# A change to a kernel

A Trainium2 kernel in raw Bass. Each change is traced through the code before it is run; then its result is given, and at the end why.

## The inputs

From the reference program:

~~~python
D_MODEL = 1024
BATCH = 1
SEQ = 256
DEPTH = 2
HEAD_DIM = 64
A_HEADS = 8
B_HEADS = 4
C_HEADS = 4
A_WIDTH = A_HEADS * HEAD_DIM
B_WIDTH = B_HEADS * HEAD_DIM
C_WIDTH = C_HEADS * HEAD_DIM
MIX_WIDTH = A_WIDTH + B_WIDTH + C_WIDTH
MOBA_BLOCK = 256
MOBA_TOPK = 3
MOBA_QCHUNK = 128
RET_CHUNK = 256
MLSTM_CHUNK = 128
PAD_MULT = 256
CONV_K = 4
RMS_EPS = 1e-6
HEAD_NORM_EPS = 1e-5
ROPE_BASE = 10000.0
SPLIT_SIZES = [A_WIDTH] * 4 + [B_WIDTH] * 4 + [C_WIDTH] * 5 + [C_HEADS, C_HEADS]
N_IN = sum(SPLIT_SIZES)
DEPTH_2 = 1
GRID_W = 64
D_MIX = D_MODEL
N_Q_HEADS = 8
N_KV_HEADS = 2
GQA_GROUP = N_Q_HEADS // N_KV_HEADS
ATTN_W = N_Q_HEADS * HEAD_DIM
KV_W = N_KV_HEADS * HEAD_DIM
LRU_W = D_MIX - ATTN_W
LRU_BLOCKS = 8
LRU_BW = LRU_W // LRU_BLOCKS
LRU_C = 8.0
CONV_W = 4
CONV_PAD_L = 2
ROPE_THETA = 10000.0
ROPE_HALF = HEAD_DIM // 2
Q_BLOCK = 128
N_EXPERTS = 32
TOP_K = 4
D_FF = D_MODEL
SWIGLU_ALPHA = 1.702
SWIGLU_LIMIT = 7.0
MOE_BLOCK = 256
NORM_EPS = 1e-5
def setup_inputs(seed=0):
    out = dict(first_inputs(seed))
    for name, value in second_inputs(seed + 1).items():
        if name != "x":
            out[name + "_2"] = value
    return out
def setup_inputs(seed=0):
    import zlib
    import numpy as np
    out = dict(_drawn_inputs(seed))
    spreads = {}
    factors = {'b_gate_2': 8.0, 'b_up_2': 24.172, 'b_down_2': 8.0}
    for name, (base, spread) in spreads.items():
        noise = np.random.default_rng([zlib.crc32(name.encode()), seed]).standard_normal(out[name].shape)
        drawn = base * np.exp(spread * noise) if base else spread * noise
        out[name] = __import__('jax').numpy.asarray(drawn.astype(out[name].dtype))
    for name, factor in factors.items():
        out[name] = (out[name] * factor).astype(out[name].dtype)
    return out
~~~

## The kernel

This version passes the check below. Parts that the changes do not touch are left out, as marked.

~~~python
from contextlib import ExitStack
import numpy as np
import concourse.bass as bass
from concourse import mybir
F32 = mybir.dt.float32
I32 = mybir.dt.int32
U32 = mybir.dt.uint32
ALU = mybir.AluOpType
ACT = mybir.ActivationFunctionType
AX = mybir.AxisListType.X
P = 128
D = 1024
S = 256
TC = S // P
KC = D // P
HD = 64
DEPTH = 2
A_HEADS, B_HEADS, C_HEADS = 8, 4, 4
# ... lines 19 to 21 left out
E = 32
TOPK = 4
T = 64
SLOTS = 6
SLOT = 4096
CAUSAL = 3 * P
LRU_C, SWIGLU_ALPHA, SWIGLU_LIMIT = 8.0, 1.702, 7.0
RMS_EPS, HEAD_EPS, NORM_EPS = 1e-6, 1e-5, 1e-5
SCALE = HD ** -0.5
IN_GROUPS = [(4096, 264), (3072, 512), (0, 512), (512, 512), (3584, 512),
# ... lines 32 to 34 left out
BLOCK2_TURNS = 6
EXPERT_LOADS = [("w_gate_2", 0), ("w_gate_2", 1), ("w_up_2", 0), ("w_up_2", 1), ("w_down_2", 0), ("w_down_2", 1)]
EXPERT_TURNS = len(EXPERT_LOADS)
TR_L, PJ_L, SC_L = 16, 18, 27
ARG_L, RES_L, POW_L = 8, 11, 3
# ... lines 40 to 46 stand in the diff
        {"norm1": 0, "conv_w": 8, "conv_b": 24, "ba": 28, "bi": 36, "lam": 44, "attn_g": 52, "lru_g": 56, "norm2": 60}.items()}
N_ROWS = DEPTH * N_ROWS1 + 68
N_PARAM_LOADS = 3 * DEPTH + 9 + 6
def shape_constants():
    f = np.float32
# ... lines 52 to 88 left out
    at, pos = {}, 0
    for k, v in t.items():
        at[k] = (pos, v.shape[1])
        pos += v.shape[1]
    return np.concatenate([v.astype(f) for v in t.values()], 1), at
def build(nc, ins, out):
    consts_at = ins["consts_at"]
    ctx = ExitStack()
    with ctx:
        def sb(name, shape, dt=F32):
            return ctx.enter_context(nc.sbuf_tensor(name, shape, dt))
        def sem(name):
            return ctx.enter_context(nc.semaphore(name))
        ring = sb("ring", [P, SLOTS + 2, SLOT])
# ... lines 103 to 107 left out
        const = sb("const", [P, ins["consts"].shape[1]])
# ... lines 109 to 111 left out
        ident, ones = K("ident"), K("ones")
        x = sb("x", [P, TC, D])
        xn = sb("xn", [P, TC, D])
# ... lines 115 to 123 left out
        roww = sb("roww", [P, D])
        qkw = sb("qkw", [P, 2, HD])
        brout = sb("brout", [P, E])
        small = sb("small", [P, 256])
# ... lines 128 to 131 left out
        mem4 = sb("mem4", [P, C_HEADS * CAUSAL])
        mem5 = sb("mem5", [P, 6 * CAUSAL])
# ... lines 134 to 138 left out
        eg = before(0, 1024, (4, S))
# ... lines 140 to 156 left out
        free_at = consts_at["swap"][0]
# ... lines 158 to 178 left out
        top_at = sb("top_at", [P, TC, 8], U32)
        n_more, n_before = sb("n_more", [P, E], I32), sb("n_before", [P, E], I32)
        at = [0]
        def piece(*shape):
            n = int(np.prod(shape))
            a = mem2[:, at[0]:at[0] + n]
# ... lines 185 to 208 stand in the diff
        w_in_slot = [sem(f"w_in_slot{i}") for i in range(SLOTS + 2)]
        w_used = sem("w_used")
        load_begun = sem("load_begun")
        x_ready = sem("x_ready")
        xn_ready = sem("xn_ready")
        xw_ready = sem("xw_ready")
        tr_ready, tr_used = sem("tr_ready"), sem("tr_used")
        pj_ready, pj_used = sem("pj_ready"), sem("pj_used")
        sc_ready, sc_used = sem("sc_ready"), sem("sc_used")
        out_ready = sem("out_ready")
        act_arg, act_res = sem("act_arg"), sem("act_res")
        pow_arg, pow_res = sem("pow_arg"), sem("pow_res")
        probs_ready = sem("probs_ready")
        qkC_ready, rotB_ready = sem("qkC_ready"), sem("rotB_ready")
# ... lines 223 to 237 stand in the diff
            def go(self, i):
                i.then_inc(self.s, 1)
                self.n += 1
            def wait(self):
                self.eng.wait_ge(self.s, self.base + self.n)
            def do(self, i):
                self.go(i)
                self.wait()
# ... lines 246 to 253 left out
        for name, key, pat in (("norm1_g_2", "norm1", "(c p) -> c p"), ("conv_w_2", "conv_w", "t (c p) -> (t c) p"),
# ... lines 255 to 258 left out
            src = ins[name][0].rearrange(pat, p=P)
# ... lines 260 to 267 left out
        slot_base = [DEPTH * n + 1 for n in in_loads]
        @block.sync
        def _(sp):
# ... lines 271 to 276 left out
            def load(slot, dst, src):
                sp.dma_start(dst, src).then_inc(w_in_slot[slot], 16)
# ... lines 279 to 281 left out
            def slot_free(turn, l):
                if turn >= SLOTS:
                    sp.wait_ge(pj_ready, l * PJ_L + (PJ_0 + 2 * (turn - SLOTS + 1)))
                elif turn in (3, 4):
                    sp.wait_ge(out_ready, l * OUT_L + (OUT_0 - 4 + turn))
                else:
                    sp.wait_ge(pj_ready, l * PJ_L + [1, 3, 5, 0, 0, 1][turn])
                sp.sem_inc(load_begun, 1)
            with sp.Fori(0, DEPTH) as l:
                w_in = ins["w_in"][bass.ds(l, 1)].rearrange("a k n -> (a k) n")
                w_out = ins["w_out"][bass.ds(l, 1)].rearrange("a k n -> (a k) n")
                for turn in range(LAYER_TURNS - 1):
                    slot_free(turn, l)
                    if turn < len(IN_GROUPS):
                        load_cols(turn % SLOTS, w_in, *IN_GROUPS[turn])
                    else:
                        load_cols(turn % SLOTS, w_out, 512 * (turn - len(IN_GROUPS)), 512)
            for turn in range(BLOCK2_TURNS):
                slot_free(turn, DEPTH)
                if turn < len(IN2_GROUPS):
# ... lines 302 to 339 stand in the diff
        def _(pool):
            def load(dst, src, s):
                pool.dma_start(dst, src).then_inc(s, 16)
            load(wr[:, :, :], ins["w_router_2"][0].rearrange("(k p) n -> p k n", p=P), wr_in)
            load(roww[:, :], ins["final_norm_w"].partition_broadcast(P), roww_in)
# ... lines 345 to 347 left out
            def power(n, count):
                pool.wait_ge(pow_arg, count)
                pool.tensor_tensor(small[:, 32:32 + n], small[:, 0:n], minus_half[:, 0:n], ALU.pow).then_inc(pow_res, 1)
# ... lines 351 to 359 left out
            pool.wait_ge(sc_ready, DEPTH * SC_L)
            pool.memset(lru_w[:, :, :], 0.0).then_inc(lru_w_zero, 1)
            power2(4)
            pool.wait_ge(x_ready, 2 * DEPTH + 4)
            load(roww[:, :], ins["norm2_g_2"][0].partition_broadcast(P), roww_in)
# ... lines 365 to 374 stand in the diff
            load(roww[:, :], ins["final_g_2"].partition_broadcast(P), roww_in)
            power2(2)
        @block.scalar
        def _(act):
            A = nc.scalar.activation
            for dst, src in param_loads[1::2]:
                act.dma_start(dst, src).then_inc(params_in, 16)
# ... lines 382 to 385 left out
            def squares(s, ready, src, unread, at=64):
                for c in range(TC):
                    act.wait_ge(s, ready + (c + 1))
                    i = A(unread[:, c, :], src[:, c, :], ACT.Square, accum_out=small[:, at + c:at + 1 + c])
                i.then_inc(act_res, 1)
            with act.Fori(0, DEPTH) as l:
# ... lines 392 to 394 left out
                def used(i):
                    i.then_inc(pj_used, 1)
# ... lines 397 to 490 left out
            for d in range(2):
                for g in range(2):
                    for h in range(2):
                        b = unit2(6 + 4 * d + 2 * g + h)
                        for j in range(2):
                            c = 2 * h + j
                            i = A(gate[d][g][:, c, :], b[:, S * j:S * (j + 1)], ACT.Tanh, scale=0.5,
                                  bias=half_b[:, 8 * g + 4 * d + c:8 * g + 4 * d + c + 1])
# ... lines 499 to 503 left out
            for pair in range(4):
# ... lines 505 to 513 left out
                for j in range(2):
                    for c in range(TC):
                        n = 2 * j + c
                        i = A(p2[:, 2 * (pair % 2) + j, S * c:S * (c + 1)], score_banks(pair)[j][:, S * c:S * (c + 1)], ACT.Exp,
                              scale=SCALE, bias=neg2[:, 4 * (pair % 2) + n:4 * (pair % 2) + n + 1],
                              accum_out=sum2[:, 4 * (pair % 2) + n:4 * (pair % 2) + n + 1])
                i.then_inc(act_res, 1)
            for dst, src in ((sqL, gate[0][0]), (sqA, ao)):
                arg2()
                A(dst[:, :, :], src[:, :, :], ACT.Square).then_inc(act_res, 1)
            squares(x_ready, 2 * DEPTH + 4, x, xn)
            arg2()
            for c in range(TC):
                i = A(expL[:, c, :], logits[:, c, :], ACT.Exp, bias=negL[:, c:c + 1])
            i.then_inc(act_res, 1)
            act.sem_inc(ex["y_out"], 1)
# ... lines 530 to 563 stand in the diff
            tp = nc.tensor.transpose
            def arrived(slot, n):
                pe.wait_ge(w_in_slot[slot], n * 16)
            def slot_cols(slot, n):
                return ring[:, slot, 0:KC * n].rearrange("p (k n) -> p k n", n=n)
# ... lines 569 to 578 left out
            def causal_scores(b, stationary, moving, r):
                mm(b[:, 0:S], stationary[r:r + HD, 0:P], moving[r:r + HD, :], start=True, stop=True)
                return mm(b[:, S:CAUSAL], stationary[r:r + HD, P:S], moving[r:r + HD, P:S], start=True, stop=True,
                          skip_group_check=True)
# ... lines 583 to 759 left out
            def tr2():
                pe.wait_ge(tr_used, tr_n[0] - 1)
                tr_n[0] += 1
                return TR[tr_n[0] % 2]
# ... lines 764 to 862 left out
            def lru_rows(n):
# ... lines 864 to 866 left out
                i.then_inc(out_ready, 1)
# ... lines 868 to 870 left out
            attn_rows((1, 3), False).then_inc(out_ready, 1)
            pe.wait_ge(act_res, DEPTH * RES_L + 14)
# ... lines 873 to 878 left out
            i.then_inc(tr_ready, 1)
            pe.wait_ge(tr_used, tr_n[0])
            lru_rows(2)
            lru_rows(3)
            def halves(f):
# ... lines 884 to 913 stand in the diff
            pe.wait_ge(wr_in, 16)
            for c in range(TC):
                for k in range(KC):
# ... lines 917 to 1021 stand in the diff
            def bc(a, n):
                return a.unsqueeze(2).to_broadcast([a.shape[0], a.shape[1], n])
            v.wait_ge(x_in, 16)
            v.sem_inc(x_ready, 2)
            v.wait_ge(tr_ready, 1)
            v.tensor_copy(cols_all[:, 0:N_ROWS], TR[1][:, 0:N_ROWS]).then_inc(tr_used, 1)
            v.wait_ge(tr_used, 1)
            with v.Fori(0, DEPTH) as l:
# ... lines 1030 to 1032 left out
                def result(n):
                    v.wait_ge(act_res, l * RES_L + n)
                def tr(u):
                    v.wait_ge(tr_ready, l * TR_L + (u + 2))
# ... lines 1037 to 1044 left out
                def gated(out, tanh, z):
                    return stt(out=out, in0=tanh, scalar=1.0, in1=z, op0=ALU.add, op1=ALU.mult)
# ... lines 1047 to 1250 left out
            def result2():
                res.n += 1
                res.wait()
            def powered(i):
                i.then_inc(pow_arg, 1)
                n_pow[0] += 1
                v.wait_ge(pow_res, n_pow[0])
            def tr2():
                n_tr[0] += 1
                v.wait_ge(tr_ready, n_tr[0])
                return TR[n_tr[0] % 2]
            def tr2_done(i):
                i.then_inc(tr_used, 1)
            def rstd(eps):
                powered(ts(small[:, 0:2], small[:, 64:66], 1.0 / D, eps, ALU.mult, ALU.add))
# ... lines 1266 to 1461 left out
            def select(at0, at1, ready):
                st2.go(ts(sel[:, 0, :], iota[:, 0:T], at0, None, ALU.is_equal))
                ts(sel[:, 1, :], iota[:, 0:T], at1, None, ALU.is_equal).then_inc(ready, 1)
# ... lines 1465 to 1486 left out
            for k in range(TOPK):
                for c in range(TC):
                    at = top_atf[:, c, k:k + 1]
# ... lines 1490 to 1494 left out
                if k < TOPK - 1:
                    st.wait()
            result2()
            v.wait_ge(mask_ready, 1)
            st.do(tt(gates, expL, mask, ALU.mult))
            st.do(v.tensor_reduce(rsum, gates, AX, ALU.add))
            st.do(v.reciprocal(rsum, rsum))
            tt(gates, gates, bc(rsum, E), ALU.mult).then_inc(gates_ready, 1)
# ... lines 1503 to 1617 stand in the diff
        'w_gate_2', 'b_gate_2', 'w_up_2', 'b_up_2', 'w_down_2', 'b_down_2', 'final_g_2']
def kernel(**inputs):
    import concourse.bacc as _bacc
    from concourse.bass_utils import run_bass_kernel_spmd as _run
    nc = _bacc.Bacc("TRN2", target_bir_lowering=False, num_devices=1)
    arrays, args = {}, {}
    tables, where = shape_constants()
# ... lines 1625 to 1633 left out
~~~

## The check

Each version is built for the chip and then run in the instruction-level simulator with its race detector on. The run must end, and the outputs must be finite and agree with the reference within bounds. A version can fail by a data race, a semaphore race, a deadlock, NaN or inf, wrong values, a read of memory that it has not written, or a refusal by the build. The simulator fills memory that was never written with NaN and refuses most reads of bytes that still belong to an earlier tile.

## Change 1, to the kernel above

~~~diff
--- before.py
+++ after.py
@@ -40,7 +40,10 @@
 OUT_L = 4
 PJ_0, OUT_0 = 5, 2
 STEPS_L = 105
-MAIN_STEPS, PRE_STEPS, EX_STEPS = 6, 1, 8
+BLOCK_STEPS = 4
+RING = SLOTS + 2
+RING_EXPERTS = 4
+MAX_BLOCKS = 48
 N_ROWS1 = 28
 COL1 = {"norm": 0, "conv_w": 8, "conv_b": 24}
 COL2 = {k: DEPTH * N_ROWS1 + v for k, v in
@@ -185,24 +188,29 @@
             at[0] += n
             return a if len(shape) == 1 else a.rearrange("p (c n) -> p c n", c=shape[0])
         logits, mask, expL, gates, half_gates = (piece(TC, E) for _ in range(5))
-        top, top_atf, place = piece(TC, 8), piece(TC, 8), piece(TC, E + 1)
-        negL, rsum, rest = piece(TC), piece(TC), piece(TC)
+        top, top_atf, place = piece(TC, 8), piece(TC, 8), piece(TC, E)
+        negL, rsum = piece(TC), piece(TC)
         nblk, ncum = piece(E), piece(E)
+        slot_at, slot_gate = piece(TC, MAX_BLOCKS), piece(TC, MAX_BLOCKS)
+        of_expert = piece(MAX_BLOCKS)[0:2 * E, :]
+        blocks_of, block_0, block_1, slot_0, mine = (piece(1)[0:2 * E, :] for _ in range(5))
+        totals = piece(E)
+        n_total = sb("n_total", [P, 1], I32)
         gatesT = mem4[0:E, D:D + S]
+        placeT = mem4[0:E, D + S:D + 2 * S]
         bdown = mem4[0:E, 0:D]
-        bias = const[:, free_at:free_at + 2 * D].rearrange("p (m n) -> p m n", m=2)
+        bias = const[0:2 * E, free_at:free_at + D]
         xs_sb, xT, g_sb, tanh_g = (mem1[:, 512 * i:512 * (i + 1)] for i in range(4))
         u_sb, h_sb, hT_sb, y_sb = (mem3[:, 512 * i:512 * (i + 1)] for i in range(4))
-        xTx, yx_sb = mem5[:, 0:512], mem5[:, 512:1024]
-        gT, gTx = mem5[:, 1024:1280], mem5[:, 1280:1536]
+        gT = mem5[:, 1024:1280]
         sel = mem5[:, 1536:1664].rearrange("p (c n) -> p c n", c=TC)
         selg = mem5[:, 1664:1920].rearrange("p (c n) -> p c n", c=TC)
-        bsel = mem5[:, 1920:1984]
+        bsel = mem5[0:2 * E, 1920:1984]
         bank = [ctx.enter_context(nc.psum_tensor(f"bank{i}", [P, 512], F32)) for i in range(8)]
         PJ, TR, SC = bank[0:4], bank[4:6], bank[6:8]
         LB = [bank[6], bank[7], bank[4], bank[5]]
-        DB = [bank[0], bank[2], bank[6], bank[7]]
-        GB, UB, YB, XS, XTB, HTB, OB = bank[0], bank[1], bank[2], bank[3], bank[4], bank[5], bank[6:8]
+        OUT = [bank[2], bank[3], bank[6], bank[7]]
+        GXS, UXT, YHT, GTB = bank[0], bank[1], bank[4], bank[5]
         x_in, consts_in = sem("x_in"), sem("consts_in")
         ident_in = sem("ident_in")
         params_in, roww_in = sem("params_in"), sem("roww_in")
@@ -223,15 +231,15 @@
         yC_ready, yB_ready = sem("yC_ready"), sem("yB_ready")
         fills = sem("fills")
         dve_step = sem("dve_step")
-        ex_step = sem("ex_step")
         xc_ready, lru_w_in, lru_w_zero = sem("xc_ready"), sem("lru_w_in"), sem("lru_w_zero")
         qk_ready, lru_ready, y2_ready = sem("qk_ready"), sem("lru_ready"), sem("y2_ready")
-        bias_zero, bias_in, bdown_in, wr_in = sem("bias_zero"), sem("bias_in"), sem("bdown_in"), sem("wr_in")
+        bias_in, bdown_in, wr_in = sem("bias_in"), sem("bdown_in"), sem("wr_in")
         mask_ready, gates_ready, count_ready = sem("mask_ready"), sem("gates_ready"), sem("count_ready")
+        tables_ready, first_ready = sem("tables_ready"), sem("first_ready")
         out_done = sem("out_done")
         ex = {n: sem("ex_" + n) for n in
-              ("sel", "xs", "xs_out", "xt", "xt_out", "gu", "gc", "eg", "h", "ht", "ht_out", "y", "y_out",
-               "selg", "gt", "gt_out", "o", "acc", "pe", "dve", "act", "bsel")}
+              ("sel", "xs", "xs_out", "xt", "xt_out", "g", "u", "gc", "eg", "h", "ht", "ht_out", "y", "y_out",
+               "selg", "gt", "gt_out", "bsel", "out")}
         class Steps:
             def __init__(self, eng, s, base=0):
                 self.eng, self.s, self.base, self.n = eng, s, base, 0
@@ -302,38 +310,34 @@
                     load_cols(turn, ins["w_in_2"][0], *IN2_GROUPS[turn])
                 else:
                     load_cols(turn, ins["w_out_2"][0], 512 * (turn - len(IN2_GROUPS)), 512)
-            def load_expert(e, free, odd):
-                for turn, (name, h) in enumerate(EXPERT_LOADS):
-                    free(turn)
-                    src = ins[name][0, e, 512 * h:512 * h + 512, :]
-                    slot = turn + (SLOTS if odd and turn < 2 else 0)
-                    load(slot, ring[:, slot, :], src.rearrange("a (p c) n -> p (a c n)", p=P))
-            def free_of_block2(turn):
-                if turn < 4:
-                    sp.wait_ge(pj_ready, PJ_0 + DEPTH * PJ_L + [2, 4, 6, 16][turn])
+            def load_turn(e, n):
+                name, h = EXPERT_LOADS[n % EXPERT_TURNS]
+                src = ins[name][0, e, 512 * h:512 * h + 512, :]
+                load(n % RING, ring[:, n % RING, :], src.rearrange("a (p c) n -> p (a c n)", p=P))
+            def free_before_experts(n):
+                if n < 4:
+                    sp.wait_ge(pj_ready, PJ_0 + DEPTH * PJ_L + [2, 4, 6, 16][n])
+                elif n < 6:
+                    sp.wait_ge(out_ready, OUT_0 + OUT_L * DEPTH + n)
+                elif n == 6:
+                    sp.wait_ge(x_ready, 2 * DEPTH + 6)
                 else:
-                    sp.wait_ge(out_ready, OUT_0 + OUT_L * DEPTH + turn)
-            def free_of_layers(turn):
-                if turn == 0:
-                    sp.wait_ge(x_ready, 2 * DEPTH + 6)
-                elif turn == 1:
                     sp.wait_ge(out_ready, OUT_0 + OUT_L * DEPTH + 6)
+            round_turns = RING_EXPERTS * EXPERT_TURNS
+            for n in range(round_turns):
+                if n < RING:
+                    free_before_experts(n)
                 else:
-                    sp.wait_ge(w_used, turn + 1)
-            def expert_free(e, turn):
-                if turn < 2:
-                    sp.wait_ge(w_used, (e - 2) * EXPERT_TURNS + (turn + 1))
-                else:
-                    sp.wait_ge(w_used, (e - 1) * EXPERT_TURNS + (turn + 1))
+                    sp.wait_ge(w_used, n - RING + 1)
                 sp.sem_inc(load_begun, 1)
-            load_expert(slice(0, 1), free_of_block2, 0)
-            load_expert(slice(1, 2), free_of_layers, 1)
-            with sp.Fori(0, E // 2 - 1) as pair:
-                for odd in range(2):
-                    e = pair * 2 + (2 + odd)
-                    load_expert(bass.ds(e, 1), lambda turn: expert_free(e, turn), odd)
-            for c in range(TC):
-                sp.wait_ge(x_ready, 2 * DEPTH + 9 + c)
+                load_turn(slice(n // EXPERT_TURNS, n // EXPERT_TURNS + 1), n)
+            with sp.Fori(0, E // RING_EXPERTS - 1) as turn:
+                for n in range(round_turns):
+                    sp.wait_ge(w_used, turn * round_turns + (round_turns + n - RING + 1))
+                    sp.sem_inc(load_begun, 1)
+                    load_turn(bass.ds(turn * RING_EXPERTS + (RING_EXPERTS + n // EXPERT_TURNS), 1), n)
+            for c in range(TC):
+                sp.wait_ge(x_ready, 2 * DEPTH + 7 + c)
                 sp.dma_start(out[0, P * c:P * (c + 1), :], xn[:, c, :]).then_inc(out_done, 16)
             sp.wait_ge(out_done, 16 * TC)
         @block.gpsimd
@@ -365,10 +369,8 @@
             power2(20)
             power2(4)
             pool.wait_ge(x_ready, 2 * DEPTH + 6)
-            pool.memset(bias[:, :, :], 0.0).then_inc(bias_zero, 1)
-            pool.wait_ge(bias_zero, 1)
-            load(bias[0:E, 0, :], ins["b_gate_2"][0], bias_in)
-            load(bias[0:E, 1, :], ins["b_up_2"][0], bias_in)
+            load(bias[0:E, :], ins["b_gate_2"][0], bias_in)
+            load(bias[E:2 * E, :], ins["b_up_2"][0], bias_in)
             load(bdown[:, :], ins["b_down_2"][0], bdown_in)
             power2(2)
             pool.wait_ge(xn_ready, DEPTH + 2)
@@ -530,34 +532,25 @@
             act.wait_ge(ex["xs"], 1)
             by_chunk = lambda a: a.rearrange("q (p c) -> q c p", c=4)
             as_chunks = lambda a: a.rearrange("q (c p) -> q c p", c=4)
-            A(as_chunks(xs_sb), by_chunk(XS[:, :]), ACT.Copy).then_inc(ex["xs_out"], 1)
-            act.wait_ge(count_ready, 2)
-            with act.Fori(0, E) as e:
-                first = act.value_load(n_before[0:1, bass.ds(e, 1)], min_val=0, max_val=16)
-                more = act.value_load(n_more[0:1, bass.ds(e, 1)], min_val=0, max_val=3)
-                with act.If(more > 0):
-                    with act.Fori(0, more) as b:
-                        j = first + b
-                        pe_at = lambda n: act.wait_ge(ex["pe"], j * 8 + n)
-                        dve_at = lambda n: act.wait_ge(ex["dve"], j * 7 + n)
-                        pe_at(1)
-                        A(as_chunks(xs_sb), by_chunk(XS[:, :]), ACT.Copy).then_inc(ex["act"], 1)
-                        dve_at(3)
-                        A(tanh_g, g_sb, ACT.Tanh, scale=SWIGLU_ALPHA / 2).then_inc(ex["act"], 1)
-                        pe_at(5)
-                        A(hT_sb, HTB[:, :], ACT.Copy).then_inc(ex["act"], 1)
-                        pe_at(6)
-                        A(yx_sb, YB[:, :], ACT.Copy).then_inc(ex["act"], 1)
-                act.wait_ge(ex["gc"], e + 1)
+            A(as_chunks(xs_sb), by_chunk(GXS[:, :]), ACT.Copy).then_inc(ex["xs_out"], 1)
+            act.wait_ge(count_ready, 3)
+            blocks = act.value_load(n_total[0:1, 0:1], min_val=E, max_val=MAX_BLOCKS - 1)
+            with act.Fori(0, blocks) as j:
+                act.wait_ge(ex["gc"], j + 1)
                 A(tanh_g, g_sb, ACT.Tanh, scale=SWIGLU_ALPHA / 2).then_inc(ex["eg"], 1)
-                act.wait_ge(ex["xs"], e + 2)
-                A(as_chunks(xs_sb), by_chunk(XS[:, :]), ACT.Copy).then_inc(ex["xs_out"], 1)
-                act.wait_ge(ex["ht"], e + 1)
-                A(hT_sb, HTB[:, :], ACT.Copy).then_inc(ex["ht_out"], 1)
-                act.wait_ge(w_used, e * EXPERT_TURNS + EXPERT_TURNS)
-                act.wait_ge(ex["o"], e * 2 + 2)
-                A(y_sb, YB[:, :], ACT.Copy).then_inc(ex["y_out"], 1)
-            squares(x_ready, 2 * DEPTH + 6, x, ring[:, 0, 0:2 * D].rearrange("p (c d) -> p c d", c=TC))
+                act.wait_ge(ex["xs"], j + 2)
+                A(as_chunks(xs_sb), by_chunk(GXS[:, :]), ACT.Copy).then_inc(ex["xs_out"], 1)
+                act.wait_ge(ex["ht"], j + 1)
+                A(hT_sb, YHT[:, :], ACT.Copy).then_inc(ex["ht_out"], 1)
+                act.wait_ge(ex["y"], j + 1)
+                A(y_sb, YHT[:, :], ACT.Copy).then_inc(ex["y_out"], 1)
+            unread = ring[:, 0, 0:2 * D].rearrange("p (n d) -> p n d", n=4)
+            for c in range(TC):
+                act.wait_ge(ex["out"], c + 1)
+                for h in range(2):
+                    n = 2 * c + h
+                    i = A(unread[:, n, :], OUT[n][:, :], ACT.Square, scale=D ** -0.5, accum_out=small[:, 64 + n:65 + n])
+            i.then_inc(act_res, 1)
         @block.tensor
         def _(pe):
             mm = nc.tensor.matmul
@@ -884,30 +877,33 @@
                 for n in range(2):
                     i = f(n, slice(T * n, T * (n + 1)))
                 return i
-            def gather(sel):
-                for c in range(TC):
-                    i = halves(lambda n, at: mm(XS[at, :], sel[:, c, :], xn[:, c, 512 * n:512 * (n + 1)],
+            def gather():
+                for c in range(TC):
+                    i = halves(lambda n, at: mm(GXS[at, :], sel[:, c, :], xn[:, c, 512 * n:512 * (n + 1)],
                                                 start=(c == 0), stop=(c == TC - 1), skip_group_check=True))
                 return i
             def turn4(dst, src):
                 for c in range(4):
                     i = tp(dst[:, P * c:P * (c + 1)], src[:, P * c:P * (c + 1)], ident)
                 return i
-            def product(dst, slot, lhs, h, done, odd):
-                w = ring[:, slot + (SLOTS if odd and slot < 2 else 0), :].rearrange("p (c n) -> p c n", c=4)
+            def product(dst, slot, lhs, h, first, last):
+                w = ring[:, slot, :].rearrange("p (c n) -> p c n", c=4)
                 for c in range(4):
                     i = halves(lambda n, at: mm(dst[at, :], lhs[:, c, T * h:T * (h + 1)], w[:, c, 512 * n:512 * (n + 1)],
-                                                start=(h == 0 and c == 0), stop=(done and h == 1 and c == 3),
-                                                skip_group_check=True))
+                                                start=(first and c == 0), stop=(last and c == 3), skip_group_check=True))
                 return i
-            def biases(m):
-                return halves(lambda n, at: mm((GB, UB)[m][at, :], bsel[:, :], bias[:, m, 512 * n:512 * (n + 1)],
-                                               start=False, stop=True, skip_group_check=True))
-            def add_up(c, gT, y, banks=OB):
-                return halves(lambda n, at: mm(banks[n][:, :], gT[at, P * c:P * (c + 1)], y[at, :], start=True, stop=True))
-            def turn_gates(i=None):
-                for c in range(TC):
-                    i = tp(XS[:, P * c:P * (c + 1)], selg[:, c, :], ident)
+            def biases():
+                for m, dst in enumerate((GXS, UXT)):
+                    of = slice(E * m, E * (m + 1))
+                    i = halves(lambda n, at: mm(dst[at, :], bsel[of, :], bias[of, 512 * n:512 * (n + 1)],
+                                                start=True, stop=False, skip_group_check=True))
+                return i
+            def add_up(c):
+                return halves(lambda n, at: mm(OUT[2 * c + n][:, :], gT[at, P * c:P * (c + 1)], y_sb[at, :],
+                                               start=False, stop=False, skip_group_check=True))
+            def turn_gates():
+                for c in range(TC):
+                    i = tp(GTB[:, P * c:P * (c + 1)], selg[:, c, :], ident)
                 return i
             chunked = lambda a: a.rearrange("p (c q) -> p c q", c=4)
             turn_tokens(x_ready, 2 * DEPTH + 6, x)
@@ -917,105 +913,112 @@
                     i = mm(PJ[0][:, E * c:E * (c + 1)], hT[:, k, P * c:P * (c + 1)], wr[:, k, :],
                            start=(k == 0), stop=(k == KC - 1), skip_group_check=True)
             i.then_inc(out_ready, 1)
+            for c in range(TC):
+                for h in range(2):
+                    mm(OUT[2 * c + h][:, :], ident, x[:, c, 512 * h:512 * (h + 1)], start=True, stop=False,
+                       skip_group_check=True)
             pe.wait_ge(mask_ready, 1)
             before = K("before")
-            mm(PJ[1][:, 0:E], before, mask[:, 0, :], start=True, stop=True)
-            mm(PJ[1][:, E:2 * E], ones, mask[:, 0, :], start=True, stop=False, skip_group_check=True)
-            mm(PJ[1][:, E:2 * E], before, mask[:, 1, :], start=False, stop=True, skip_group_check=True)
-            mm(PJ[1][:, 2 * E:3 * E], ones, mask[:, 0, :], start=True, stop=False, skip_group_check=True)
-            mm(PJ[1][:, 2 * E:3 * E], ones, mask[:, 1, :], start=False, stop=True, skip_group_check=True).then_inc(out_ready, 1)
+            counts, totals = PJ[0], PJ[1]
+            mm(counts[:, 0:E], before, mask[:, 0, :], start=True, stop=True)
+            mm(counts[:, E:2 * E], ones, mask[:, 0, :], start=True, stop=False, skip_group_check=True)
+            mm(counts[:, E:2 * E], before, mask[:, 1, :], start=False, stop=True, skip_group_check=True).then_inc(out_ready, 1)
+            mm(totals[:, 0:E], ones, mask[:, 0, :], start=True, stop=False, skip_group_check=True)
+            mm(totals[:, 0:E], ones, mask[:, 1, :], start=False, stop=True, skip_group_check=True)
+            for m in range(2):
+                for c in range(TC):
+                    i = mm(totals[E * m:E * (m + 1), E:E + 1], mask[:, c, :], ones[:, 0:1], start=(c == 0),
+                           stop=(c == TC - 1), skip_group_check=True)
+            i.then_inc(out_ready, 1)
             pe.wait_ge(gates_ready, 1)
             b = tr2()
             for c in range(TC):
                 i = tp(b[0:E, P * c:P * (c + 1)], gates[:, c, :], ident)
             i.then_inc(tr_ready, 1)
             pe.wait_ge(ex["sel"], 1)
-            gather(sel).then_inc(ex["xs"], 1)
+            gather().then_inc(ex["xs"], 1)
+            pe.wait_ge(first_ready, 1)
+            b = tr2()
+            for m in range(2):
+                i = mm(b[E * m:E * (m + 1), 0:1], before[0:E, 0:E], blocks_of[0:E, :], start=True, stop=True,
+                       skip_group_check=True)
+            i.then_inc(tr_ready, 1)
+            b = tr2()
+            for c in range(TC):
+                i = tp(b[0:E, P * c:P * (c + 1)], place[:, c, :], ident)
+            i.then_inc(tr_ready, 1)
+            pe.wait_ge(ex["xs_out"], 1)
+            turn4(UXT, xs_sb).then_inc(ex["xt"], 1)
+            pe.wait_ge(tr_used, tr_n[0] - 1)
+            pe.wait_ge(bdown_in, 16)
+            for c in range(TC):
+                for h in range(2):
+                    mm(OUT[2 * c + h][:, :], gatesT[:, P * c:P * (c + 1)], bdown[:, 512 * h:512 * (h + 1)],
+                       start=False, stop=False, skip_group_check=True)
             pe.wait_ge(tr_used, tr_n[0])
-            pe.wait_ge(bdown_in, 16)
-            for c in range(TC):
+            pe.wait_ge(tables_ready, 1)
+            b = tr2()
+            for n, src in enumerate((placeT, gatesT)):
+                for c in range(TC):
+                    o = MAX_BLOCKS * (2 * n + c)
+                    i = mm(b[:, o:o + MAX_BLOCKS], src[:, P * c:P * (c + 1)], of_expert[0:E, :], start=True, stop=True,
+                           skip_group_check=True)
+            i.then_inc(tr_ready, 1)
+            pe.wait_ge(tr_used, tr_n[0])
+            pe.wait_ge(count_ready, 3)
+            pe.wait_ge(bias_in, 32)
+            def expert_block(e, j, turn, at, last):
+                def arrived_turn(t):
+                    n = EXPERT_TURNS * at + t
+                    before_experts = slot_base[n % RING] if n % RING < SLOTS else 0
+                    arrived(n % RING, turn * (RING_EXPERTS * EXPERT_TURNS // RING) + (before_experts + n // RING + 1))
+                    return n % RING
+                def used(i):
+                    if last:
+                        i.then_inc(w_used, 1)
+                pe.wait_ge(ex["xt_out"], j + 1)
+                pe.wait_ge(ex["bsel"], j + 1)
+                biases()
                 for h in range(2):
-                    i = mm(DB[2 * c + h][:, :], gatesT[:, P * c:P * (c + 1)], bdown[:, 512 * h:512 * (h + 1)],
-                           start=True, stop=True)
-                i.then_inc(out_ready, 1)
-                if c == 0:
-                    pe.wait_ge(ex["xs_out"], 1)
-                    turn4(XTB, xs_sb).then_inc(ex["xt"], 1)
-            pe.wait_ge(count_ready, 2)
-            pe.wait_ge(bias_in, 32)
-            with pe.Fori(0, E // 2) as pair:
-                for odd in range(2):
-                    e = pair * 2 + odd
+                    i = product(GXS, arrived_turn(h), chunked(xT), h, False, h == 1)
+                    used(i)
+                pe.sem_inc(ex["g"], 1) if last else i.then_inc(ex["g"], 1)
+                for h in range(2):
+                    i = product(UXT, arrived_turn(2 + h), chunked(xT), h, False, h == 1)
+                    used(i)
+                pe.sem_inc(ex["u"], 1) if last else i.then_inc(ex["u"], 1)
+                pe.wait_ge(ex["gc"], j + 1)
+                pe.wait_ge(ex["sel"], j + 2)
+                gather().then_inc(ex["xs"], 1)
+                pe.wait_ge(ex["y_out"], j + 1)
+                pe.wait_ge(ex["gt_out"], j + 1)
+                for c in range(TC):
+                    add_up(c)
+                pe.wait_ge(ex["h"], j + 1)
+                turn4(YHT, h_sb).then_inc(ex["ht"], 1)
+                pe.wait_ge(ex["xs_out"], j + 2)
+                turn4(UXT, xs_sb).then_inc(ex["xt"], 1)
+                pe.wait_ge(ex["selg"], j + 1)
+                turn_gates().then_inc(ex["gt"], 1)
+                pe.wait_ge(ex["ht_out"], j + 1)
+                for h in range(2):
+                    i = product(YHT, arrived_turn(4 + h), chunked(hT_sb), h, h == 0, h == 1)
+                    used(i)
+                pe.sem_inc(ex["y"], 1) if last else i.then_inc(ex["y"], 1)
+            with pe.Fori(0, E // RING_EXPERTS) as turn:
+                for at in range(RING_EXPERTS):
+                    e = turn * RING_EXPERTS + at
                     first = pe.value_load(n_before[0:1, bass.ds(e, 1)], min_val=0, max_val=16)
                     more = pe.value_load(n_more[0:1, bass.ds(e, 1)], min_val=0, max_val=3)
-                    def weights(turn):
-                        if turn >= 2:
-                            arrived(turn, e + (slot_base[turn] + 1))
-                        elif odd:
-                            arrived(SLOTS + turn, pair + 1)
-                        else:
-                            arrived(turn, pair + (slot_base[turn] + 1))
                     with pe.If(more > 0):
                         with pe.Fori(0, more) as b:
-                            j = first + b
-                            up = lambda i: i.then_inc(ex["pe"], 1)
-                            act_at = lambda n: pe.wait_ge(ex["act"], j * 4 + n)
-                            dve_at = lambda n: pe.wait_ge(ex["dve"], j * 7 + n)
-                            dve_at(1)
-                            up(gather(sel))
-                            act_at(1)
-                            up(turn4(XTB, xs_sb))
-                            dve_at(2)
-                            pe.wait_ge(ex["bsel"], e + 1)
-                            for turn in range(4):
-                                weights(turn)
-                                product((GB, UB)[turn // 2], turn, chunked(xTx), turn % 2, False, odd)
-                                if turn % 2:
-                                    up(biases(turn // 2))
-                            turn_gates()
-                            dve_at(4)
-                            up(turn4(HTB, h_sb))
-                            act_at(3)
-                            pe.wait_ge(ex["y_out"], e + 1)
-                            for h in range(2):
-                                weights(4 + h)
-                                i = product(YB, 4 + h, chunked(hT_sb), h, True, odd)
-                            up(i)
-                            act_at(4)
-                            dve_at(5)
-                            up(add_up(0, gTx, yx_sb))
-                            up(add_up(1, gTx, yx_sb, (XTB, HTB)))
-                    pe.wait_ge(ex["xt_out"], e + 1)
-                    pe.wait_ge(ex["bsel"], e + 1)
-                    for turn in range(4):
-                        weights(turn)
-                        product((GB, UB)[turn // 2], turn, chunked(xT), turn % 2, False, odd).then_inc(w_used, 1)
-                        if turn == 1:
-                            biases(0)
-                    biases(1).then_inc(ex["gu"], 1)
-                    pe.wait_ge(ex["sel"], e + 2)
-                    gather(sel).then_inc(ex["xs"], 1)
-                    pe.wait_ge(ex["y_out"], e + 1)
-                    pe.wait_ge(ex["gt_out"], e + 1)
-                    add_up(0, gT, y_sb).then_inc(ex["o"], 1)
-                    pe.wait_ge(ex["xs_out"], e + 2)
-                    turn4(XTB, xs_sb).then_inc(ex["xt"], 1)
-                    pe.wait_ge(ex["h"], e + 1)
-                    turn4(HTB, h_sb).then_inc(ex["ht"], 1)
-                    pe.wait_ge(ex["ht_out"], e + 1)
-                    for h in range(2):
-                        weights(4 + h)
-                        product(YB, 4 + h, chunked(hT_sb), h, True, odd).then_inc(w_used, 1)
-                        if h == 0:
-                            pe.wait_ge(ex["acc"], e * 2 + 1)
-                            add_up(1, gT, y_sb).then_inc(ex["o"], 1)
-                            pe.wait_ge(ex["selg"], e + 1)
-                            turn_gates().then_inc(ex["gt"], 1)
-            pe.wait_ge(ex["y_out"], E + 1)
-            pe.wait_ge(ex["gt_out"], E + 1)
-            add_up(0, gT, y_sb).then_inc(ex["o"], 1)
-            pe.wait_ge(ex["acc"], 2 * E + 1)
-            add_up(1, gT, y_sb).then_inc(ex["o"], 1)
+                            expert_block(e, e + first + b, turn, at, False)
+                    expert_block(e, e + first + more, turn, at, True)
+            blocks = pe.value_load(n_total[0:1, 0:1], min_val=E, max_val=MAX_BLOCKS - 1)
+            pe.wait_ge(ex["y_out"], blocks + 1)
+            pe.wait_ge(ex["gt_out"], blocks + 1)
+            for c in range(TC):
+                add_up(c).then_inc(ex["out"], 1)
         @block.vector
         def _(v):
             tt, ts, stt = v.tensor_tensor, v.tensor_scalar, v.scalar_tensor_tensor
@@ -1503,115 +1506,92 @@
             v.wait_ge(gates_ready, 1)
             st.go(ts(half_gates, gates, 0.5, None, ALU.mult))
             v.wait_ge(out_ready, OUT_0 + OUT_L * DEPTH + 7)
-            st.go(v.memset(place[:, :, E:E + 1], -1.0))
-            st.do(stt(out=place[:, :, 0:E], in0=PJ[1][:, 0:2 * E].rearrange("p (c e) -> p c e", c=2), scalar=1.0, in1=mask,
+            st.do(stt(out=place, in0=PJ[0][:, 0:2 * E].rearrange("p (c e) -> p c e", c=2), scalar=1.0, in1=mask,
                       op0=ALU.add, op1=ALU.mult))
-            st.do(ts(place[:, :, 0:E], place[:, :, 0:E], -1.0, None, ALU.add))
+            st.do(ts(place, place, -1.0, None, ALU.add))
             st2 = st
             select(place[:, 0, 0:1], place[:, 1, 0:1], ex["sel"])
-            st.do(ts(nblk, PJ[1][:, 2 * E:3 * E], float(T), None, ALU.is_gt))
+            v.wait_ge(out_ready, OUT_0 + OUT_L * DEPTH + 8)
+            st.go(v.tensor_copy(mine, PJ[1][0:2 * E, E:E + 1]))
+            st.do(v.tensor_copy(totals, PJ[1][:, 0:E]))
+            st.do(ts(blocks_of, mine, float(T), 1.0, ALU.is_gt, ALU.add))
             for b in range(2, S // T):
-                st.do(stt(out=nblk, in0=PJ[1][:, 2 * E:3 * E], scalar=float(T * b), in1=nblk, op0=ALU.is_gt, op1=ALU.add))
+                i = stt(out=blocks_of, in0=mine, scalar=float(T * b), in1=blocks_of, op0=ALU.is_gt, op1=ALU.add)
+                i.then_inc(first_ready, 1) if b == S // T - 1 else st.do(i)
+            b = tr2()
+            tr2_done(v.tensor_copy(gatesT, b[0:E, 0:S]))
+            b = tr2()
+            first = b[0:2 * E, 0:1]
+            st.go(v.tensor_copy(block_0, first))
+            st.go(tt(block_1, blocks_of, first, ALU.add))
+            tr2_done(ts(slot_0, first, float(T), None, ALU.mult))
+            st.wait()
+            v.wait_ge(tr_used, n_tr[0])
+            blocks = iota[:, 0:MAX_BLOCKS]
+            st.do(ts(of_expert, blocks[0:2 * E, :], block_0, None, ALU.is_ge))
+            stt(out=of_expert, in0=blocks[0:2 * E, :], scalar=block_1, in1=of_expert, op0=ALU.is_lt, op1=ALU.mult).then_inc(tables_ready, 1)
+            b = tr2()
+            tr2_done(ts(placeT, b[0:E, 0:S], slot_0[0:E, :], None, ALU.add))
+            st.go(tt(bsel[:, :], ident[0:2 * E, 0:1].to_broadcast([2 * E, T]), ident[0:2 * E, E:E + 1].to_broadcast([2 * E, T]),
+                     ALU.add))
+            v.wait_ge(ex["xt"], 1)
+            v.tensor_copy(xT, UXT[:, :]).then_inc(ex["xt_out"], 1)
+            st.wait()
+            v.sem_inc(ex["bsel"], 1)
+            st.go(v.memset(y_sb, 0.0))
+            st.go(v.memset(gT, 0.0))
+            st.do(ts(nblk, totals, float(T), None, ALU.is_gt))
+            for b in range(2, S // T):
+                st.do(stt(out=nblk, in0=totals, scalar=float(T * b), in1=nblk, op0=ALU.is_gt, op1=ALU.add))
             st.do(v.tensor_tensor_scan(ncum, ones[:, 0:E], nblk, 0.0, ALU.mult, ALU.add))
             v.tensor_copy(n_more[:, :], nblk).then_inc(count_ready, 1)
             tt(n_before[:, :], ncum, nblk, ALU.subtract).then_inc(count_ready, 1)
+            ts(n_total[:, :], ncum[:, E - 1:E], float(E), None, ALU.add).then_inc(count_ready, 1)
             b = tr2()
-            tr2_done(v.tensor_copy(gatesT, b[0:E, 0:S]))
-            st.go(v.memset(y_sb, 0.0))
-            st.go(v.memset(gT, 0.0))
-            v.tensor_copy(bsel[:, :], ident[:, 0:1].to_broadcast([P, T])).then_inc(ex["bsel"], 1)
-            for c in range(TC):
-                v.wait_ge(out_ready, OUT_0 + OUT_L * DEPTH + 8 + c)
+            tables = b[:, 0:4 * MAX_BLOCKS].rearrange("p (n c j) -> p n c j", n=2, c=TC)
+            st.go(stt(out=slot_at, in0=blocks.unsqueeze(1).to_broadcast([P, TC, MAX_BLOCKS]), scalar=-float(T),
+                      in1=tables[:, 0, :, :], op0=ALU.mult, op1=ALU.add))
+            tr2_done(ts(slot_gate, tables[:, 1, :, :], 0.5, None, ALU.mult))
+            st.wait()
+            v.wait_ge(tr_used, n_tr[0])
+            v.wait_ge(count_ready, 3)
+            v.sem_inc(ex["gt_out"], 1)
+            blocks = v.value_load(n_total[0:1, 0:1], min_val=E, max_val=MAX_BLOCKS - 1)
+            st_main = st.base + st.n
+            with v.Fori(0, blocks) as j:
+                st2 = Steps(v, dve_step, j * BLOCK_STEPS + st_main)
+                v.wait_ge(ex["xs"], j + 1)
+                select(slot_at[:, 0, bass.ds(j + 1, 1)], slot_at[:, 1, bass.ds(j + 1, 1)], ex["sel"])
+                for c in range(TC):
+                    i = ts(selg[:, c, :], iota, slot_at[:, c, bass.ds(j, 1)], slot_gate[:, c, bass.ds(j, 1)], ALU.is_equal,
+                           ALU.mult)
+                    i.then_inc(ex["selg"], 1) if c else st2.go(i)
+                v.wait_ge(ex["g"], j + 1)
+                ts(g_sb, GXS[:, :], SWIGLU_LIMIT, None, ALU.min).then_inc(ex["gc"], 1)
+                v.wait_ge(ex["eg"], j + 1)
+                st2.go(gated(g_sb, tanh_g, g_sb))
+                v.wait_ge(ex["u"], j + 1)
+                st2.do(ts(u_sb, UXT[:, :], SWIGLU_LIMIT, -SWIGLU_LIMIT, ALU.min, ALU.max))
+                stt(out=h_sb.rearrange("q (c p) -> q p c", c=4), in0=u_sb.rearrange("q (p c) -> q p c", c=4), scalar=1.0,
+                    in1=g_sb.rearrange("q (p c) -> q p c", c=4), op0=ALU.add, op1=ALU.mult).then_inc(ex["h"], 1)
+                of = of_expert[0:2 * E, bass.ds(j + 1, 1)].to_broadcast([2 * E, T])
+                v.tensor_copy(bsel[:, :], of).then_inc(ex["bsel"], 1)
+                v.wait_ge(ex["xt"], j + 2)
+                v.tensor_copy(xT, UXT[:, :]).then_inc(ex["xt_out"], 1)
+                v.wait_ge(ex["gt"], j + 1)
+                v.tensor_copy(gT, GTB[:, 0:S]).then_inc(ex["gt_out"], 1)
+                assert st2.n == BLOCK_STEPS, f"BLOCK_STEPS = {st2.n}"
+            res.n += 1
+            res.wait()
+            powered(stt(out=small[:, 0:2], in0=small[:, 64:68:2], scalar=NORM_EPS, in1=small[:, 65:69:2], op0=ALU.add,
+                        op1=ALU.add))
+            v.wait_ge(roww_in, 48)
+            for c in range(TC):
                 for h in range(2):
-                    part = x[:, c, 512 * h:512 * (h + 1)]
-                    st.go(tt(part, part, DB[2 * c + h][:, :], ALU.add))
-                st.wait()
-                if c == 0:
-                    v.wait_ge(ex["xt"], 1)
-                    v.tensor_copy(xT, XTB[:, :]).then_inc(ex["xt_out"], 1)
-            v.sem_inc(ex["gt_out"], 1)
-            def select_gates(at, e):
-                for c in range(TC):
-                    i = ts(selg[:, c, :], iota, at[c], half_gates[:, c, bass.ds(e, 1)], ALU.is_equal, ALU.mult)
-                    yield i
-            def hidden(ready, gc_ready, up_ready, tanh_ready):
-                i = ts(g_sb, GB[:, :], SWIGLU_LIMIT, None, ALU.min)
-                gc_ready(i)
-                tanh_ready()
-                st2.go(gated(g_sb, tanh_g, g_sb))
-                up_ready()
-                st2.do(ts(u_sb, UB[:, :], SWIGLU_LIMIT, -SWIGLU_LIMIT, ALU.min, ALU.max))
-                stt(out=h_sb.rearrange("q (c p) -> q p c", c=4), in0=u_sb.rearrange("q (p c) -> q p c", c=4), scalar=1.0,
-                    in1=g_sb.rearrange("q (p c) -> q p c", c=4), op0=ALU.add, op1=ALU.mult).then_inc(ready, 1)
-            def add_sums(c, ready, banks=OB):
-                for n in range(2):
-                    i = tt(x[:, c, 512 * n:512 * (n + 1)], x[:, c, 512 * n:512 * (n + 1)], banks[n][:, :], ALU.add)
-                    i.then_inc(ready, 1) if n else st2.go(i)
-            st_main = st.base + st.n
-            with v.Fori(0, E) as e:
-                first = v.value_load(n_before[0:1, bass.ds(e, 1)], min_val=0, max_val=16)
-                more = v.value_load(n_more[0:1, bass.ds(e, 1)], min_val=0, max_val=3)
-                st2 = Steps(v, ex_step, first * EX_STEPS + e * PRE_STEPS)
-                st2.go(v.tensor_copy(rest, place[:, :, bass.ds(e, 1)].rearrange("p c a -> p (c a)")))
-                assert st2.n == PRE_STEPS
-                with v.If(more > 0):
-                    with v.Fori(0, more) as b:
-                        j = first + b
-                        st2 = Steps(v, ex_step, j * EX_STEPS + (e * PRE_STEPS + PRE_STEPS))
-                        done = ex["dve"]
-                        pe_at = lambda n: v.wait_ge(ex["pe"], j * 8 + n)
-                        act_at = lambda n: v.wait_ge(ex["act"], j * 4 + n)
-                        st2.wait()
-                        st2.do(ts(rest, rest, -float(T), None, ALU.add))
-                        select(rest[:, 0:1], rest[:, 1:2], done)
-                        for i in select_gates([rest[:, 0:1], rest[:, 1:2]], e):
-                            st2.go(i)
-                        pe_at(2)
-                        v.tensor_copy(xTx, XTB[:, :]).then_inc(done, 1)
-                        pe_at(3)
-                        hidden(done, lambda i: i.then_inc(done, 1), lambda: pe_at(4), lambda: (act_at(2), st2.wait()))
-                        pe_at(5)
-                        v.tensor_copy(gTx, XS[:, 0:S]).then_inc(done, 1)
-                        pe_at(7)
-                        add_sums(0, done)
-                        pe_at(8)
-                        add_sums(1, done, (XTB, HTB))
-                        assert st2.n == EX_STEPS, f"EX_STEPS = {st2.n}"
-                v.wait_ge(ex_step, (first + more) * EX_STEPS + (e * PRE_STEPS + PRE_STEPS))
-                st2 = Steps(v, dve_step, e * MAIN_STEPS + st_main)
-                v.wait_ge(ex["xs"], e + 1)
-                select(place[:, 0, bass.ds(e + 1, 1)], place[:, 1, bass.ds(e + 1, 1)], ex["sel"])
-                for c, i in enumerate(select_gates([place[:, 0, bass.ds(e, 1)], place[:, 1, bass.ds(e, 1)]], e)):
-                    i.then_inc(ex["selg"], 1) if c else st2.go(i)
-                v.wait_ge(ex["gu"], e + 1)
-                hidden(ex["h"], lambda i: i.then_inc(ex["gc"], 1), lambda: None, lambda: (v.wait_ge(ex["eg"], e + 1), st2.wait()))
-                v.tensor_copy(bsel[:, :], ident[:, bass.ds(e + 1, 1)].to_broadcast([P, T])).then_inc(ex["bsel"], 1)
-                v.wait_ge(ex["xt"], e + 2)
-                v.tensor_copy(xT, XTB[:, :]).then_inc(ex["xt_out"], 1)
-                v.wait_ge(ex["o"], e * 2 + 1)
-                add_sums(0, ex["acc"])
-                v.wait_ge(ex["o"], e * 2 + 2)
-                add_sums(1, ex["acc"])
-                v.wait_ge(ex["gt"], e + 1)
-                v.tensor_copy(gT, XS[:, 0:S]).then_inc(ex["gt_out"], 1)
-                assert st2.n == MAIN_STEPS, f"MAIN_STEPS = {st2.n}"
-            st = Steps(v, dve_step, st_main + E * MAIN_STEPS)
-            st2 = st
-            v.wait_ge(ex["o"], 2 * E + 1)
-            add_sums(0, ex["acc"])
-            v.wait_ge(ex["acc"], 2 * E + 1)
-            v.sem_inc(x_ready, 1)
-            v.wait_ge(ex["o"], 2 * E + 2)
-            add_sums(1, ex["acc"])
-            v.wait_ge(ex["acc"], 2 * E + 2)
-            v.sem_inc(x_ready, 1)
-            result2()
-            rstd(NORM_EPS)
-            v.wait_ge(roww_in, 48)
-            for c in range(TC):
-                i = stt(out=xn[:, c, :], in0=x[:, c, :], scalar=small[:, 32 + c:33 + c], in1=roww[:, :], op0=ALU.mult,
-                        op1=ALU.mult)
-                i.then_inc(x_ready, 1)
+                    part = slice(512 * h, 512 * (h + 1))
+                    i = stt(out=xn[:, c, part], in0=OUT[2 * c + h][:, :], scalar=small[:, 32 + c:33 + c], in1=roww[:, part],
+                            op0=ALU.mult, op1=ALU.mult)
+                    i.then_inc(x_ready, 1) if h else i.then_inc(dve_step, 1)
 _INS = ['x', 'norm_w', 'w_in', 'conv_w', 'conv_b', 'gate_bias', 'ret_norm_w', 'mlstm_norm_w', 'w_out', 'final_norm_w',
         'norm1_g_2', 'w_in_2', 'q_norm_g_2', 'k_norm_g_2', 'conv_w_2', 'conv_b_2', 'lru_wa_2', 'lru_ba_2', 'lru_wi_2',
         'lru_bi_2', 'lru_lam_2', 'attn_out_g_2', 'lru_out_g_2', 'w_out_2', 'norm2_g_2', 'w_router_2', 'b_router_2',
~~~

### Trace

1. The diff in order.
 - Constants: BLOCK_STEPS = 4, RING = 8, RING_EXPERTS = 4, MAX_BLOCKS = 48.
 - Buffers: adds slot_at, slot_gate, of_expert, block_0, block_1, slot_0, n_total, placeT. `bias` becomes 64 partitions and the zeroing goes.
 - Banks: OUT = 2, 3, 6, 7; GXS = 0; UXT = 1; YHT = 4; GTB = 5.
 - Semaphores: adds tables_ready, first_ready, ex g, u, out; drops ex_step and ex pe/dve/act/acc/o/gu.
 - Sync: the ring runs through 8 slots in 24-load rounds.
 - Pool: two bias loads.
 - Act: one dynamic loop over blocks, then squares from OUT.
 - PE: new counts, tables, `expert_block`, accumulation in OUT.
 - Vector: tables, block loop, final norm from PSUM.

2. Does the block total fit 48 columns? There are 256*4 = 1024 assignments. An additional block of an expert needs more than 64 rows, so at most floor(1024/65) = 15 exist, and the total is at most 47. The last trip, j = 46, reads column 47, which exists. n_total's upper bound 47 matches.

3. Are the tables right? `placeT` holds place + 64*first; `of_expert[e, j]` is 1 for block_0 <= j < block_1. slot_at = place + 64*first - 64*j. With first = 5, j = 6 and place = 70 it gives 6. An unselected token gives -1 at j = 5 and -65 at j = 6, matching no iota. A column past the total gives -64*j. slot_gate is half the gate, as half_gates was. iota's definition is left out; both the old and new gate selections compare its full width, and gT is used by halves.

4. PSUM bits in the count banks: `counts[:, E:2E]` is a finished start/add pair, after a completed first group. Column E of `totals` starts after columns 0:E have received both adds. Its two quadrants are handled one after the other, each start then add. The start flag therefore clears no open group.

5. PSUM bits in OUT: `mm(OUT[2*c+h], ident, x..., start=True)` covers all 128 partitions and 512 columns. Bias and `add_up` use start=False. The printed matmuls between them go to banks 0, 1, 4 and 5, so the sum survives. In `add_up`, row tile 0 goes to OUT[2c] and row tile 64 to OUT[2c+1], which are distinct banks. The two bias row tiles, 0 and 32, likewise go to banks 0 and 1.

6. Ring: turn 0, n = 8 waits w_used 1; n = 23 waits 16. In the loop, turn 0 and n = 0 waits 24 - 8 + 1 = 17; the last, turn 6 and n = 23, waits 144 + 24 + 23 - 7 = 184, and 192 increments come. Arrival count in slot n%8 is turn*3 + base + n//8 + 1; with n = 23 and turn 7 that is base + 24, and 192/8 = 24 loads per slot. These agree.

7. Setup reuse: is bank 1 still read when `turn4(UXT, xs_sb)` writes it? Vector copies mine and totals, and st.do waits, before first_ready, which PE awaits. Bank 0: place is computed before ex sel, which precedes gather. The table banks are closed by the tr_used waits. bsel is ident column 0 plus column 32, ones at rows 0 and 32, and `st.wait()` comes before its sem_inc.

8. Block loop counts on Vector: sel chunk 0, selg chunk 0, gated, u_sb make 4, equal to BLOCK_STEPS. Final handoff: PE waits y_out blocks+1, and act gives 1 + blocks. gt_out likewise. ex sel needs blocks+1: the first plus blocks. No cycle shows: before g, PE needs xt_out and bsel, both produced in the previous trip.

9. Reuse inside a block. Gather into GXS waits gc j+1, so the clamp has read it. turn4 into UXT waits h j+1 earlier, so u has been read. turn4 into YHT waits y_out j+1. GTB is rewritten after gt_out j+1. These close the return direction for the four rewrites named.

10. Forward direction of the same banks. For a block that is not last, `i.then_inc(ex["g"], 1)` rides on the product's final matmul. For the last block of an expert, `used(i)` gives that matmul w_used, and then the line is `pe.sem_inc(ex["g"], 1) if last`. Does anything make PE wait for the matmul before the sem_inc? Between them there is nothing: `used` only attaches the increment, and no wait on w_used stands on PE. The Trainium skill, on PSUM, says a sequencer-only increment waits only for dispatch of earlier engine instructions, so it may fire while the matmul is in flight; the increment must ride on the matmul or on a drain.

11. Could the consumer have another wait that covers it? Vector does `v.wait_ge(ex["g"], j + 1)` and at once `ts(g_sb, GXS[:, :], ...)`. Vector never waits w_used; only sync does, and eight loads later. For j = 0 with a one-block expert 0, the eight half products of h = 1 write bank 0, and the read has only the bare increment behind it. The same holds for ex u against `ts(u_sb, UXT...)`, and for ex y against act's `A(y_sb, YHT[:, :], ...)`.

12. Does a later wait rescue u or y? ex u's consumer has waited only eg, xs and g. ex y's consumer has waited ht, which precedes the product. The removed act code waited on `w_used, e * EXPERT_TURNS + EXPERT_TURNS`, a completion count of exactly this product; that wait went with the diff. The other sem_incs printed on Vector follow a completion wait (`st.wait()`) or grant an initial credit. Only the PE ones hand over unfinished engine work.

13. Reach: every expert has a last block, so all 32 meet it. PE write and Vector read of one bank and quadrant are unordered, also a collision in the skill's terms. If the increment were treated as in order with completion, the rest would agree.

14. Final norm: small 64..67 get squares scaled by 1/D, summed in pairs with eps; OUT is read by Vector after act's res increment, so the two readers do not overlap. Nothing else found. The forecast is a data race on GXS in the first last block, with UXT and YHT behind it.

Verdict before the run: it fails with a data race (chance of passing: 24 in 100).

### Result

The version failed with a data race.

~~~text
PsumBankConflict: PSUM bank conflict (core 0): DVE READ(bank0) and the earlier PE WRITE(bank0) both use PSUM bank 0, partitions 0-31, and nothing orders them: the earlier instruction is PE instruction #1121 and engine DVE is only synchronized with PE instructions through #1102.
Prior Instruction I-2037 :  PE Matmult out=[dt.float32@bank0_set:[[512, 64], [1, 512]]] in=[dt.float32@ring_set+7168:[[32768, 128], [1, 512]], dt.float32@mem1_set+960:[[2048, 128], [1, 64]]] start_tensor_calc=False stop_tensor_calc=True tile_size=(128, 64) tile_position=(0, 0) 
Current Instruction I-3846 : DVE TensorScalarPtr wait:S[ex_g]>=R[DVE_tmp_3802] out=[dt.float32@mem1_set+1024:[[2048, 128], [1, 512]]] in=[dt.float32@bank0_set:[[512, 128], [1, 512]], 7] op0=AluOpType.min reverse0=False op1=AluOpType.bypass reverse1=False apply_transpose=False is_tensor_scalar_addr=False is_scalar_tensor_tensor=False is_tensor_tensor_scan=False negate_second_output=False  update:S[ex_gc]++1
~~~

## Trying a fix

Step 10 found it: I-2037, PE #1121, is the h = 1, c = 3 gate matmul (ring+7168, mem1+960) still writing bank0 when I-3846 clamps it. The bare `ex["g"]` increment orders DVE only through #1102. Steps 11 and 12 name the twins, u and y.

~~~diff
--- before.py
+++ after.py
@@ -977,4 +977,10 @@
                     if last:
                         i.then_inc(w_used, 1)
+                def hand_over(i, s, turns):
+                    if last:
+                        pe.wait_ge(w_used, turn * (RING_EXPERTS * EXPERT_TURNS) + (EXPERT_TURNS * at + turns))
+                        pe.sem_inc(s, 1)
+                    else:
+                        i.then_inc(s, 1)
                 pe.wait_ge(ex["xt_out"], j + 1)
                 pe.wait_ge(ex["bsel"], j + 1)
@@ -983,9 +989,9 @@
                     i = product(GXS, arrived_turn(h), chunked(xT), h, False, h == 1)
                     used(i)
-                pe.sem_inc(ex["g"], 1) if last else i.then_inc(ex["g"], 1)
+                hand_over(i, ex["g"], 2)
                 for h in range(2):
                     i = product(UXT, arrived_turn(2 + h), chunked(xT), h, False, h == 1)
                     used(i)
-                pe.sem_inc(ex["u"], 1) if last else i.then_inc(ex["u"], 1)
+                hand_over(i, ex["u"], 4)
                 pe.wait_ge(ex["gc"], j + 1)
                 pe.wait_ge(ex["sel"], j + 2)
@@ -1005,5 +1011,5 @@
                     i = product(YHT, arrived_turn(4 + h), chunked(hT_sb), h, h == 0, h == 1)
                     used(i)
-                pe.sem_inc(ex["y"], 1) if last else i.then_inc(ex["y"], 1)
+                hand_over(i, ex["y"], 6)
             with pe.Fori(0, E // RING_EXPERTS) as turn:
                 for at in range(RING_EXPERTS):
~~~

PE now increments g, u and y only after `w_used` counts that product's final matmul: 24*turn + 6*at + 2, 4 or 6, ending at 192. Non-last blocks add nothing to `w_used`, so the counts hold. The waited increments ride on matmuls already issued, so no cycle arises. What remains is a fault hidden behind the first block, such as the reads of OUT, whose groups never set stop, or the final norm. Chance of passing: 83 in 100.

The patched version passed the check.

The run confirms the cause for g; the waits for u and y were not tested alone, and the patched version was not run on a chip. The patch cures the fault: PE now waits for its own matmuls three times in each last block. "still writing" overreads `nothing orders them`. The forecast's "only after `w_used`" holds for last blocks; the others increment on the matmul. The message gives #1102 as the last PE instruction that DVE is ordered behind, but does not say which wait provides that order.

## Why change 1 failed

The Trainium skill (PSUM) asks that a handoff ride on the producing engine instruction or on a drain; a wait on PE for a count that such an instruction raises also proves completion. Before the change `biases(1).then_inc(ex["gu"], 1)` rode on the last matmul into the gate and up banks, and act's `w_used` wait covered y.

By the skill page a chip is exposed too: `PSUM_COLLISION` with wrong reads, or a stale sum (not run).

The trace in hindsight. The forecast was right, and by the real cause. Steps 10 and 11 decided it, and both hold. Recounted: 47 blocks at most, waits 1, 16, 17 and 184, 192 releases, 24 loads per slot, four block steps. Step 2 reaches its right bound by a wrong division: a further additional block of the same expert costs 64 rows, not 65, but 16 additional blocks would still need at least 16*64 + 1 = 1025 rows. Step 3 touches `iota`, whose definition is left out. The message settles step 13's condition about in-order increments for g: the checker does not treat the increment as completion. The same pattern for u and y, named in steps 11 and 12, was not reported but is removed in the patched version.

To carry over. When a handoff from a compute engine uses a standalone `sem_inc` in place of an increment on the producing instruction, check that a wait or an explicit drain ahead of the `sem_inc`, or a wait of its consumer, proves that instruction complete.
